# A change to a kernel

A Trainium2 kernel in raw Bass. Each change is traced through the code before it is run; then its result is given, and at the end why.

## The inputs

From the reference program:

~~~python
D_MODEL = 1024
BATCH = 1
SEQ = 1024
DEPTH = 1
HEAD_DIM = 64
MIX_WIDTH = D_MODEL
RWKV_WIDTH = 3 * D_MODEL // 8
LRU_WIDTH = D_MODEL // 4
SBA_WIDTH = MIX_WIDTH - RWKV_WIDTH - LRU_WIDTH
RWKV_HEADS = RWKV_WIDTH // HEAD_DIM
LRU_BLOCKS = LRU_WIDTH // HEAD_DIM
SBA_HEADS = SBA_WIDTH // HEAD_DIM
DECAY_RANK = 64
ICLR_RANK = 64
GATE_RANK = 128
RWKV_GN_EPS = 64e-5
CONV_WIDTH = 4
LRU_C = 8.0
SBA_BLOCK = 128
RWKV_COLS = 3 * RWKV_WIDTH + DECAY_RANK + ICLR_RANK + GATE_RANK
LRU_COLS = 2 * LRU_WIDTH
SBA_COLS = 3 * SBA_WIDTH
IN_COLS = RWKV_COLS + LRU_COLS + SBA_COLS
N_EXPERTS = 16
N_GROUPS = 4
EXPERTS_PER_GROUP = N_EXPERTS // N_GROUPS
TOP_K = 2
D_EXPERT = 512
MOE_BLOCK = 256
ALPHA = (2.0 * DEPTH) ** 0.25
BETA = (8.0 * DEPTH) ** -0.25
LN_EPS = 1e-5
RMS_EPS = 1e-6
kernel_name = 'hymba_rwkv7_rglru_stickbreak_grouped_moe'
~~~

The reference program's inputs, by name, type and shape:

~~~text
x: float32 [1, 1024, 1024]
w_in: float32 [1, 1024, 3072]
shift_mu: float32 [1, 1408]
rwkv_w0: float32 [1, 384]
rwkv_w_up: float32 [1, 64, 384]
rwkv_a0: float32 [1, 384]
rwkv_a_up: float32 [1, 64, 384]
rwkv_g_up: float32 [1, 128, 384]
rwkv_k_k: float32 [1, 384]
rwkv_k_a: float32 [1, 384]
rwkv_r_k: float32 [1, 384]
rwkv_ln_g: float32 [1, 384]
rwkv_ln_b: float32 [1, 384]
lru_conv_w: float32 [1, 4, 256]
lru_conv_b: float32 [1, 256]
lru_wa: float32 [1, 4, 64, 64]
lru_ba: float32 [1, 256]
lru_wx: float32 [1, 4, 64, 64]
lru_bx: float32 [1, 256]
lru_lambda: float32 [1, 256]
lru_norm_g: float32 [1, 256]
sba_norm_g: float32 [1, 384]
w_out: float32 [1, 1024, 1024]
ln1_g: float32 [1, 1024]
ln1_b: float32 [1, 1024]
ln2_g: float32 [1, 1024]
ln2_b: float32 [1, 1024]
router_w: float32 [1024, 16]
router_b: float32 [16]
exp_w_gate: float32 [1, 16, 1024, 512]
exp_w_up: float32 [1, 16, 1024, 512]
exp_w_down: float32 [1, 16, 512, 1024]
~~~

## The kernel

This version passes the check below. Parts that the changes do not touch are left out, as marked.

~~~python
import math
from contextlib import ExitStack
import concourse.bass as bass
from concourse import mybir
F32 = mybir.dt.float32
BF16 = mybir.dt.bfloat16
I32 = mybir.dt.int32
U32 = mybir.dt.uint32
U8 = mybir.dt.uint8
ALU = mybir.AluOpType
ACT = mybir.ActivationFunctionType
AX = mybir.AxisListType
D = 1024
S = 1024
P = 128
NT = S // P
KT = D // P
RW_W, LRU_W, SBA_W = 384, 256, 384
HD = 64
C = 64
NPAIR = RW_W // P
RW_T, LRU_T, SBA_T = 11, 4, 6
RW_END = LRU_T + RW_T
CT = RW_T + LRU_T + SBA_T
V_COL = CT * P
IN_COLS = V_COL + SBA_W
HB = 512
# ... lines 28 to 33 left out
ROWS = S + P
NPE = E_N // 2
MAXR = 2 * S // C + NPE
def wait(e, sem, v):
    if v > 0:
        e.wait_ge(sem, v)
def layer_kernel(nc, t, out):
    ctx = ExitStack()
    with ctx:
        def sb(name, shape, dt=F32):
            return ctx.enter_context(nc.sbuf_tensor(name, shape, dt))
        def sem(name):
            return ctx.enter_context(nc.semaphore(name))
# ... lines 47 to 54 left out
        restart = sb("restart", [P, S], BF16)
# ... lines 56 to 60 left out
        pc = sb("pc", [P, NPAIR, S // C])
        carry = sb("carry", [P, 2])
        RK = sb("RK", [P, RW_T + 6, S])
        RW = RK[:, 0:RW_T, :]
        KB = RK[:, RW_T:RW_T + 6, :]
        YT = sb("YT", [P, KT, S])
        SQ = sb("SQ", [P, 9, S])
        XS = sb("XS", [P, 12, S])
        TT = sb("TT", [P, 3, S])
        SV = SQ[:, 6:9, :].rearrange("p a b -> p (a b)").rearrange("p (n c) -> p n c", c=SBA_W)
# ... lines 71 to 75 left out
        V_MU = vcol(RW_T)
        V_W0, V_A0, V_KK, V_KA, V_RK, V_LNG, V_LNB, V_SG = [vcol(3) for _ in range(8)]
        V_CW, V_CB, V_BA, V_BX, V_LAM, V_LG = vcol(8), vcol(2), vcol(2), vcol(2), vcol(2), vcol(2)
        V_L1G, V_L1B = vcol(KT), vcol(KT)
        V_LAST = nvec[0]
        V_NMU, V_NKA = vcol(RW_T), vcol(3)
        V_C, V_NC, V_L1 = vcol(2), vcol(2), vcol(2)
        assert nvec[0] <= 96
        def v1(i):
            return vec[:, i:i + 1]
        PS = [ctx.enter_context(nc.psum_tensor(f"PS{i}", [P, 2 * HB], F32)) for i in range(4)]
        s_const = sem("consts_loaded")
        s_derived = sem("derived_consts_dve")
# ... lines 89 to 100 stand in the diff
        s_pt, s_pu, s_pw, s_pf = [sem(f"delta_{x}_in_psum") for x in ("inverse", "inverse_transposed", "wy", "fh")]
        s_pj, s_ps = [sem(f"delta_{x}_in_psum") for x in ("jg", "state")]
        s_px = sem("inverse_start_in_psum")
        s_ks = sem("keys_turned_pool")
        s_mk, s_tok, s_zc, s_m1 = [sem(f"delta_{x}") for x in ("products_masked", "rows_copied", "z_copied", "level_copied")]
        s_wy, s_hf, s_jg, s_st, s_so = [sem(f"delta_{x}") for x in ("wy_copied", "fh_added", "jg_copied", "state", "out")]
# ... lines 107 to 116 left out
        s_acc, s_put, s_gc = sem("sums_initialized"), sem("scatter_tokens_picked"), sem("block_gate_picked")
        s_hot, s_idp, s_idx, s_x1d = [sem(x) for x in ("dispatch_one_hots", "tokens_in_psum", "block_tokens", "x1_stored")]
        s_pick = sem("block_tokens_picked")
        s_third = [sem(f"weight_thirds_loaded{k}") for k in range(5)]
        s_xg, s_xgp, s_ta, s_td = sem("block_rows"), sem("block_transposed"), sem("xgT_act"), sem("xgT_dve")
        s_g1, s_u1, s_si, s_hd = sem("gate_in_psum"), sem("up_in_psum"), sem("silu_done"), sem("hidden_done")
# ... lines 123 to 129 stand in the diff
        s_init = sem("identities_set")
        s_tl, s_ul = sem("inverse_level"), sem("inverse_transposed_level")
        s_bz, s_bx, s_bv = sem("z_in_psum"), sem("attn_transposed"), sem("attn_v_in_psum")
        s_bc = sem("attn_carry_kept")
        s_bd, s_ba, s_bt, s_bo = sem("attn_dve"), sem("attn_act"), sem("attnT_copied"), sem("attn_out_copied")
# ... lines 135 to 143 left out
        def proj_sp(e):
            for ct in range(CT):
                if ct >= 4:
                    wait(e, s_pp, ct - 3)
                e.dma_start(XS[:, 8 + ct % 4, :], t["w_in"][ct]).then_inc(s_w[ct % 4], 16)
                if ct == 0:
                    for kt in range(KT):
                        e.dma_start(XS[:, kt, :], t["xT"][kt]).then_inc(s_x[kt], 16)
# ... lines 152 to 170 stand in the diff
                        m = e.matmul(acc[:, half * HB:(half + 1) * HB], XS[:, 8 + n % 4, kt * P:(kt + 1) * P],
                                     XS[:, kt, half * HB:(half + 1) * HB], start=kt == 0, stop=kt == KT - 1)
            else:
                i = n - CT
                if i == 0:
                    for k in range(1, 4):
                        wait(e, s_w[k], 16 * (CT // 4 + 1))
                wv = XS[:, 9:12, :].rearrange("p a b -> p (a b)").rearrange("p (k c) -> p k c", k=KT)
                for kt in range(KT):
                    m = e.matmul(acc[:, 0:SBA_W], XS[:, kt, i * P:(i + 1) * P], wv[:, kt, :],
                                 start=kt == 0, stop=kt == KT - 1)
            m.then_inc(s_pp, 1)
        def proj_act(e, n):
            wait(e, s_pp, n + 1)
            if n < LRU_T:
                e.copy(YT[:, 3 + n, :], PS[n % 2][:, :]).then_inc(s_pe, 1)
            elif n < RW_END:
                r = n - LRU_T
                wait(e, s_derived, 1)
                e.activation(RW[:, r, :], PS[n % 2][:, :], ACT.Identity, scale=v1(V_NMU + r)).then_inc(s_pa, 1)
            elif n < RW_END + NPAIR:
                e.mul(SQ[:, n - RW_END, :], PS[n % 2][:, :], HD ** -0.5).then_inc(s_pe, 1)
            elif n < CT:
                e.copy(SQ[:, n - RW_END, :], PS[n % 2][:, :]).then_inc(s_pe, 1)
            else:
                e.copy(SV[:, n - CT, :], PS[n % 2][:, 0:SBA_W]).then_inc(s_pe, 1)
        def proj_dve(e, r):
            wait(e, s_pa, r + 1)
            e.scalar_tensor_tensor(RW[:, r, 1:S], PS[(r + LRU_T) % 2][:, 0:S - 1], v1(V_MU + r), RW[:, r, 1:S],
                                   ALU.mult, ALU.add).then_inc(s_pd, 1)
# ... lines 201 to 203 left out
        def lru_bufs(u):
            return KB[:, 3 * u, :], KB[:, 3 * u + 1, :], KB[:, 3 * u + 2, :], TT[:, u, :], YT[:, 3 + u, :], YT[:, 5 + u, :]
        def lru_dve(e, u):
            A, B, Cc, Dd, G, X = lru_bufs(u)
            n = [u * LD]
            def step(ins):
                ins.then_inc(s_ld, 1)
                n[0] += 1
# ... lines 212 to 218 stand in the diff
                own()
                step(e.scalar_tensor_tensor(A[:, back:S], X[:, 0:S - back], v1(V_CW + 2 * (3 - back) + u),
                                            A[:, back:S], ALU.mult, ALU.add))
            yield
            wait(e, s_la, u * LA + 1)
            own()
            step(e.tensor_scalar(B, B, 0.044715, 1.0, ALU.mult, ALU.add))
            own()
            step(e.tensor_tensor(B, B, G, ALU.mult))
            wait(e, s_la, u * LA + 2)
            own()
            step(e.scalar_tensor_tensor(G, B, 1.0, G, ALU.add, ALU.mult))
            wait(e, s_la, u * LA + 4)
            own()
            step(e.tensor_tensor(Dd, Dd, A, ALU.mult))
# ... lines 234 to 236 left out
            step(e.tensor_scalar_max(B, B, 2.0 ** -62))
            wait(e, s_la, u * LA + 8)
            own()
            step(e.tensor_tensor(A, X, A, ALU.subtract))
            wait(e, s_la, u * LA + 9)
            own()
            step(e.tensor_tensor(Dd, Dd, A, ALU.mult))
            own()
            step(e.tensor_tensor_scan(A, Cc, Dd, 0.0, ALU.mult, ALU.add))
            own()
            step(e.scalar_tensor_tensor(A, G, 0.5, A, ALU.mult, ALU.mult))
            yield
            wait(e, s_la, u * LA + 12)
            own()
            step(e.scalar_tensor_tensor(G, A, v1(V_LG + u), B, ALU.mult, ALU.mult))
# ... lines 252 to 258 stand in the diff
                wait(e, s_la, u * LA + 1)
                e.activation(B, B, ACT.Tanh, scale=0.7978845608028654).then_inc(s_la, 1)
                wait(e, s_lp, u * LP + 1)
                wait(e, s_la, u * LA + 2)
                e.activation(Cc, PS[2][:, :], ACT.Sigmoid, bias=v1(V_BA + u)).then_inc(s_la, 1)
                wait(e, s_lp, u * LP + 2)
                wait(e, s_la, u * LA + 3)
                e.activation(Dd, PS[3][:, :], ACT.Sigmoid, bias=v1(V_BX + u)).then_inc(s_la, 1)
# ... lines 267 to 269 left out
                e.activation(B, Cc, ACT.Tanh, scale=v1(V_C + u)).then_inc(s_la, 1)
                return
            if part == 2:
                wait(e, s_lp, u * LP + 3)
                wait(e, s_la, u * LA + 10)
                e.activation(B, PS[2][:, :], ACT.Ln, scale=1.0 / HD, bias=consts[:, 0:1]).then_inc(s_la, 1)
                wait(e, s_la, u * LA + 11)
                e.activation(B, B, ACT.Exp, scale=-0.5).then_inc(s_la, 1)
# ... lines 278 to 280 left out
            e.activation(Cc, Cc, ACT.Exp, scale=v1(V_NC + u)).then_inc(s_la, 1)
            wait(e, s_ld, u * LD + 9)
            wait(e, s_la, u * LA + 6)
            e.activation(A, B, ACT.Ln, bias=1.0).then_inc(s_la, 1)
            wait(e, s_la, u * LA + 7)
            e.activation(X, B, ACT.Ln, scale=2.0).then_inc(s_la, 1)
            wait(e, s_ld, u * LD + 10)
            wait(e, s_la, u * LA + 8)
            e.activation(A, A, ACT.Exp, scale=0.5).then_inc(s_la, 1)
            wait(e, s_ld, u * LD + 13)
            wait(e, s_la, u * LA + 9)
            e.activation(B, A, ACT.Square).then_inc(s_la, 1)
        def heads_sum(e, acc, src):
            for half in range(2):
                m = e.matmul(acc[:, half * HB:(half + 1) * HB], head_ones[:, :], src[:, half * HB:(half + 1) * HB],
                             start=True, stop=True)
            return m
        def lru_pe(e, u, part):
            A, B = lru_bufs(u)[0:2]
            if part < 2:
# ... lines 301 to 305 left out
                for half in range(2):
                    for b in range(2):
                        q = slice(b * HD, (b + 1) * HD)
                        m = e.matmul(PS[2 + part][q, half * HB:(half + 1) * HB], lru_w[q, part, u, :],
                                     A[q, half * HB:(half + 1) * HB], start=True, stop=True)
# ... lines 311 to 313 left out
            heads_sum(e, PS[2], B).then_inc(s_lp, 1)
        RD, RA, RP = 14, 8, 4
        def rw_bufs(g):
            T = [TT[:, i, :] for i in range(3)] if g != 1 else [YT[:, 5 + i, :] for i in range(3)]
            return T + [KB[:, g, :], KB[:, 3 + g, :], YT[:, g, :], RW[:, g, :], RW[:, 3 + g, :], RW[:, 6 + g, :]]
        def rw_pre_act(e):
            wait(e, s_pd, RW_T)
            e.activation(RW[0:HD, 9, :], RW[0:HD, 9, :], ACT.Tanh)
            e.activation(RW[:, 10, :], RW[:, 10, :], ACT.Sigmoid).then_inc(s_ra, 1)
        def rw_act(e, g, part):
            T1, T2, T3, K, B, Y, r, k, v = rw_bufs(g)
            a0, d0, p0 = g * RA + 1, g * RD, g * RP
            if part == 0:
# ... lines 327 to 332 left out
                e.activation(T1, PS[2][:, :], ACT.Sigmoid, bias=v1(V_W0 + g)).then_inc(s_ra, 1)
                wait(e, s_rp, p0 + 2)
                wait(e, s_ra, a0 + 1)
                e.activation(T3, PS[3][:, :], ACT.Sigmoid, bias=v1(V_A0 + g)).then_inc(s_ra, 1)
                wait(e, s_ra, a0 + 2)
                e.activation(Y, k, ACT.Square, scale=v1(V_KK + g)).then_inc(s_ra, 1)
                return
            if part == 2:
                wait(e, s_rd, d0 + 7)
                wait(e, s_ra, a0 + 6)
                e.activation(T3, T2, ACT.Exp, scale=-DECAY).then_inc(s_ra, 1)
                wait(e, s_ra, a0 + 7)
                e.activation(T2, T2, ACT.Exp, scale=DECAY).then_inc(s_ra, 1)
                return
            exp_ln(e)
            wait(e, s_rd, d0 + 1)
            wait(e, s_ra, a0 + 3)
            e.activation(Y, Y, ACT.Ln, scale=2.0 ** 16).then_inc(s_ra, 1)
            wait(e, s_ra, a0 + 4)
            e.activation(Y, Y, ACT.Exp, scale=-0.5, bias=consts[:, 1:2]).then_inc(s_ra, 1)
            wait(e, s_rd, d0 + 3)
            wait(e, s_ra, a0 + 5)
            e.activation(T1, T1, ACT.Exp, scale=-DECAY).then_inc(s_ra, 1)
        def rw_dve(e, g):
            T1, T2, T3, K, B, Y, r, k, v = rw_bufs(g)
            a0, d0, p0 = g * RA + 1, g * RD, g * RP
            n = [d0]
# ... lines 360 to 371 left out
            step(e.tensor_tensor(T1, T2, T1, ALU.subtract))
            wait(e, s_ra, a0 + 5)
            own()
            step(e.scalar_tensor_tensor(K, k, v1(V_KK + g), Y, ALU.mult, ALU.mult))
            own()
            step(e.tensor_tensor(B, K, T3, ALU.mult))
            own()
            step(e.tensor_scalar(T3, T3, v1(V_KA + g), v1(V_NKA + g), ALU.mult, ALU.add))
# ... lines 380 to 382 left out
            step(e.scalar_tensor_tensor(Y, r, v1(V_RK + g), k, ALU.mult, ALU.mult))
# ... lines 384 to 393 left out
            step(e.tensor_copy(pc[:, g, :], T3[:, C - 1:S:C]))
            wait(e, s_ra, a0 + 8)
            own()
            step(e.tensor_tensor(B, B, T2, ALU.mult))
            own()
            step(e.tensor_tensor(k, k, T2, ALU.mult))
        def rw_pe(e, g, part):
            T1, T2, T3, K, B, Y, r, k, v = rw_bufs(g)
            a0, d0 = g * RA + 1, g * RD
            if part == 0:
# ... lines 404 to 406 left out
                else:
                    wait(e, s_rd, d0 - RD + 10)
                for rows, acc in ((slice(0, HD), PS[2]), (slice(HD, P), PS[3])):
                    for half in range(2):
                        m = e.matmul(acc[:, half * HB:(half + 1) * HB], w_up[rows, g * P:(g + 1) * P],
                                     RW[rows, 9, half * HB:(half + 1) * HB], start=True, stop=True)
                    m.then_inc(s_rp, 1)
            elif part == 1:
                wait(e, s_ra, a0 + 3)
                heads_sum(e, PS[2], Y).then_inc(s_rp, 1)
            else:
                wait(e, s_rd, d0 + 8)
                heads_sum(e, PS[3], Y).then_inc(s_rp, 1)
        s_iota = sem("iotas_by_pool")
        ip = TT[:, 0, 0:P].bitcast(I32)
        jf = TT[:, 0, P:2 * P].bitcast(I32)
        xr = TT[:, 0, 2 * P:3 * P].bitcast(I32)
        xrf, dff, m1, m2 = [TT[:, 0, (3 + i) * P:(4 + i) * P] for i in range(4)]
# ... lines 425 to 436 left out
        def masks_dve(e):
# ... lines 438 to 444 left out
            for i, x in enumerate((1e-6, 8 * math.log(2.0), 64e-5, 1e-5)):
                ins = e.memset(consts[:, i:i + 1], x)
            step(ins)
            step(e.memset(restart[:, 0:S:C], 0.0))
# ... lines 449 to 456 left out
            step(e.tensor_tensor(dff, jf, ip, ALU.subtract))
# ... lines 458 to 470 left out
            e.tensor_scalar(vec[:, V_NMU:V_NMU + RW_T], vec[:, V_MU:V_MU + RW_T], -1.0, 1.0, ALU.mult, ALU.add)\
                .then_inc(s_derived, 1)
# ... lines 473 to 478 left out
        def lam_act(e):
# ... lines 480 to 483 left out
            e.activation(a, a, ACT.Exp, scale=-1.0).then_inc(s_lamc, 1)
# ... lines 485 to 487 left out
        XF = XS[:, :, :].rearrange("p a b -> p (a b)")
# ... lines 489 to 504 left out
        Eb = [lay(S) for _ in range(2)]
        ATb = [lay(S) for _ in range(2)]
        assert off[0] <= 12 * S
# ... lines 508 to 517 left out
        def mats_pool(e):
            for b in range(NB):
                tk, _ = tile_of(b)
                wait(e, s_rd, RD * NPAIR)
                if b == 0:
                    wait(e, s_pp, CT + NT)
                wait(e, s_pk, 3 * b)
                dec = pc[:, :, 2 * b:2 * b + 2].rearrange("p g (c o) -> p g c o", o=1).broadcast_to([P, NPAIR, 2, C])
                for k, src in enumerate((KB[:, 3:6, tk], RW[:, 3:6, tk])):
                    e.tensor_tensor(BKC[:, k, :, :].rearrange("p g (c t) -> p g c t", c=2),
                                          src.rearrange("p g (c t) -> p g c t", c=2), dec, ALU.mult)
                for g, h, to in ((0, slice(0, P), KS[:, 0, :]), (1, DIAG[0], KS[DIAG[0], 1, :])):
                    ins = e.tensor_copy(to.rearrange("p (c t) -> p c t", c=2),
# ... lines 531 to 555 left out
        def in_quarters(e, acc, product):
            for g, h, n, c, r, q in QUARTERS:
                to, left, right = product(g, h, n, c, r, q)
                ins = e.matmul(acc[to, 3 * n * C:(3 * n + 1) * C], left, right, start=True, stop=True)
# ... lines 560 to 594 left out
        def mats_pe(e, b):
# ... lines 596 to 600 left out
            for g in range(NPAIR):
                for k, left in enumerate((KB[:, 3 + g, :], RW[:, 3 + g, :])):
                    for hh, h in enumerate(DIAG):
                        for c, r in enumerate(DIAG):
                            e.matmul(PS[2 + hh][r, g * 4 * C + k * P:g * 4 * C + (k + 1) * P], left[h, ck[c]],
                                     RK[h, g:g + RW_T + 1:RW_T, ck[c]], start=True, stop=True)
            for g in range(NPAIR):
                for hh, h in enumerate(DIAG):
                    for c, r in enumerate(DIAG):
# ... lines 610 to 618 left out
            def rows(g, bank):
                for k, src in enumerate((KS[:, g, :] if g < 2 else KB[:, g, tk], RW[:, 6 + g, tk], BKC[:, 0, g, :], BKC[:, 1, g, :])):
# ... lines 621 to 664 left out
            for g in range(NPAIR):
                for c, r in enumerate(DIAG):
                    for hh, h in enumerate(DIAG):
# ... lines 668 to 671 left out
            corners = [(c, r, hh, h) for c, r in enumerate(DIAG) for hh, h in enumerate(DIAG)]
# ... lines 673 to 689 left out
        def mats_act(e, b):
            yield
            def rows(g, bank):
                wait(e, s_pk, 3 * b + g + 1)
                e.copy(BUF[:, g, KK:KKC + 1, :], RB(bank).rearrange("p (k c) -> p k c", k=4)).then_inc(s_tok, 1)
            def level(lv):
                wait(e, s_pm, b * NM1 + lv)
                e.copy(blocks(M1), spread(PS[2 + lv % 2])).then_inc(s_m1, 1)
# ... lines 698 to 702 left out
            for lv in range(2, LEVELS):
# ... lines 704 to 707 left out
                if lv == LEVELS - 1:
                    wait(e, s_pz, b + 1)
                    e.copy(BUF[:, :, KZ, :].rearrange("p g (h c) -> p g h c", h=2),
# ... lines 711 to 715 left out
            e.copy(JG[:, :, :], PS[3][:, :].rearrange("p (c x) -> p c x", c=2)[:, :, 0:2 * GC]).then_inc(s_wy, 1)
            yield
            wait(e, s_pj, b + 1)
            e.copy(JG[:, :, :], PS[3][:, :].rearrange("p (c x) -> p c x", c=2)[:, :, 0:2 * GC]).then_inc(s_jg, 1)
            yield
        def mats_dve(e, b):
# ... lines 722 to 734 left out
            for hh, h in enumerate(DIAG):
# ... lines 736 to 763 left out
            e.tensor_tensor(HF[:, :, :, C:P], fh[:, :, :, C:P], RW[:, 0:NPAIR, tk].rearrange("p g (c t) -> p c g t", c=2),
# ... lines 765 to 769 left out
        def side_by_side(mats, piece, beside, e, b, lead=0):
# ... lines 771 to 774 left out
            for k, _ in enumerate(mats(e, b)):
# ... lines 776 to 780 left out
        ITEMS = [(half, g) for half in range(2) for g in range(NPAIR)]
        def item(j):
            half, g = ITEMS[j]
            t = slice(half * HB, (half + 1) * HB)
            return g, t, KB[:, g, t], YT[:, g, t], TT[:, 1, (j % 2) * HB:(j % 2 + 1) * HB], RB(j % 2), RB(2 + j % 2)
# ... lines 786 to 791 left out
        def rnorm_gates(e, j):
            g, t, O, Y, x, bank, squares = item(j)
            wait(e, s_f1d, j + 1)
            e.matmul(bank, g_up[:, g * P:(g + 1) * P], RW[:, 10, t], start=True, stop=True).then_inc(s_fg, 1)
# ... lines 796 to 804 left out
        def rnorm_root(e, j):
            g, t, O, Y, x, bank, squares = item(j)
            wait(e, s_fq, j + 1)
            e.activation(x, squares, ACT.Ln, scale=1.0 / HD, bias=consts[:, 2:3]).then_inc(s_fb, 1)
            wait(e, s_fb, 2 * j + 1)
            e.activation(x, x, ACT.Exp, scale=-0.5).then_inc(s_fb, 1)
# ... lines 811 to 814 left out
        def rnorm_finish(e, j):
# ... lines 816 to 818 left out
            e.scalar_tensor_tensor(O, O, v1(V_LNG + g), x, ALU.mult, ALU.mult).then_inc(s_f2d, 1)
            wait(e, s_f2d, j + 1)
            e.scalar_tensor_tensor(Y, O, v1(V_LNB + g), Y, ALU.add, ALU.add).then_inc(s_f3d, 1)
# ... lines 822 to 824 left out
        Rl = TT[:, 0, :]
# ... lines 826 to 836 left out
        BETA2 = two(TT[:, 1, :])
        carried = [sum(1 + (x[4] - x[3] == P) for x in SPANS[:u] if not x[6]) for u in range(NU + 1)]
        heads = [(hh, slice(hh * HD, (hh + 1) * HD)) for hh in range(2)]
        def sba_pe(e, j):
            step = j % KINDS
            u = j // KINDS - (2, 3, 2, 0, 2)[step]
            if not 0 <= u < NU:
                return
# ... lines 845 to 851 stand in the diff
                    ins = e.matmul(Z[:, hh, 0:w], SQ[h, g, i * P:(i + 1) * P], SQ[h, 3 + g, lo:hi],
                                   start=True, stop=True)
                ins.then_inc(s_bz, 1)
                return
            if step in (0, 2):
                hh = step // 2
# ... lines 858 to 863 left out
            half = (len(tiles) + 1) // 2
# ... lines 865 to 868 left out
            for k in (range(half) if step == 4 else range(half, len(tiles))):
# ... lines 870 to 876 left out
        def sba_turned(e, u, hh):
            if 0 <= u < NU:
# ... lines 879 to 881 left out
                e.copy(AT2[u % 2][:, hh, 0:w], PS[1][:, 0:w]).then_inc(s_bt, 1)
        def sba_act(e, j):
# ... lines 884 to 891 left out
            if step == 2 and last:
                wait(e, s_bv, u + 1)
                e.copy(YT[:, 5 + g, i * P:(i + 1) * P], PS[1][:, HB + (i % 4) * P:HB + (i % 4 + 1) * P])\
                 .then_inc(s_bo, 1)
            if step == 3:
                wait(e, s_bz, u + 1)
                if u == 0:
                    wait(e, s_pp, CT + NT)
                wait(e, s_bx, 2 * (u - 1) if u > 1 else 0)
                e.activation(E2[u % 2][:, :, 0:w], Z[:, :, 0:w], ACT.Sigmoid, scale=-1.0).then_inc(s_ba, 1)
# ... lines 902 to 943 left out
        SN = [(TT[:, 2, :], PS[0]), (TT[:, 1, :], PS[0]), (TT[:, 2, :], PS[1])]
        def snorm_square(e, g):
# ... lines 946 to 950 left out
            e.activation(SN[g][0], YT[:, 5 + g, :], ACT.Square).then_inc(s_ns, 1)
        def snorm_root(e, g):
            x, sums = SN[g]
            wait(e, s_np, g + 1)
            e.activation(x, sums[:, :], ACT.Ln, scale=1.0 / HD, bias=consts[:, 0:1]).then_inc(s_na, 1)
            wait(e, s_na, 2 * g + 1)
            e.activation(x, x, ACT.Exp, scale=-0.5).then_inc(s_na, 1)
        def snorm_pe(e, g):
            x, sums = SN[g]
# ... lines 960 to 962 left out
            heads_sum(e, sums, x).then_inc(s_np, 1)
# ... lines 964 to 984 left out
        def snorm_dve(e, g):
            wait(e, s_na, 2 * g + 2)
            e.scalar_tensor_tensor(YT[:, 5 + g, :], YT[:, 5 + g, :], v1(V_SG + g), SN[g][0], ALU.mult, ALU.mult)\
                .then_inc(s_nd, 1)
        WO = [SQ[:, i, :] for i in (5, 6, 7, 0, 3, 1, 4, 2)]
        XR = [KB[:, i, :] for i in (3, 4, 5, 0, 1, 2)]
        LN1 = [SQ[:, 8, :], TT[:, 2, :]]
        LN2 = [XS[:, 0, :], XS[:, 1, :]]
        X1 = RW[:, 0:NT, :]
        X1T = TT[:, 0, :]
        RX = RW[:, 8:11, :].rearrange("p a b -> p (a b)")
# ... lines 996 to 1001 left out
        rt_w = small(KT * E_N)
        rt_b = small(E_N)
        rt_bias, rt_sums, rt_const = small(KT * E_N), small(2 * E_N), small(2 * E_N)
# ... lines 1005 to 1018 left out
        NORM_D, NORM_A = 6, 3
# ... lines 1020 to 1023 left out
        def out_residual(e, i):
            d0 = NORM_D * i
# ... lines 1026 to 1031 left out
            wait(e, s_n1d, d0 + 1)
            for half in range(2):
                ins = e.bn_stats(st[:, 6 * half:6 * half + 6], x[:, half * HB:(half + 1) * HB])
            ins.then_inc(s_n1d, 1)
            wait(e, s_n1d, d0 + 2)
# ... lines 1037 to 1055 left out
        def out_root_act(e, i):
            m, d0, a0 = mv[:, i, :], NORM_D * i, NORM_A * i
            wait(e, s_n1d, d0 + 3)
            e.activation(m[:, 2:3], m[:, 1:2], ACT.Ln, bias=consts[:, 3:4]).then_inc(s_n1a, 1)
            wait(e, s_n1a, a0 + 1)
            e.activation(m[:, 2:3], m[:, 2:3], ACT.Exp, scale=-0.5).then_inc(s_n1a, 1)
        def out_norm_act(e, i):
            m, d0, a0 = mv[:, i, :], NORM_D * i, NORM_A * i
            wait(e, s_n1d, d0 + 4)
            wait(e, s_n1a, a0 + 2)
            e.activation(X1[:, i, :], XR[i % 6], ACT.Identity, scale=m[:, 2:3], bias=m[:, 3:4]).then_inc(s_n1a, 1)
        def store_x1(e, i):
            wait(e, s_n1d, NORM_D * (i + 1))
            e.dma_start(x1d[i * P:(i + 1) * P, :], X1[:, i, :]).then_inc(s_x1d, 16)
            if i == 0:
                e.dma_start(x1d[S:ROWS, :], X1[:, i, :]).then_inc(s_x1d, 16)
        def mixed_sp(e):
            for k, kts in enumerate(((3, 4), (5, 6))):
                wait(e, s_bz, NU // NPAIR * (k + 1))
                for kt in kts:
                    e.dma_start(WO[kt], t["w_out"][kt]).then_inc(s_wo, 16)
            wait(e, s_bz, NU)
            wait(e, s_bv, NU)
            for kt in (7, 0, 1, 2):
                e.dma_start(WO[kt], t["w_out"][kt]).then_inc(s_wo2, 16)
# ... lines 1081 to 1102 left out
        def out_pe(e, i, halves=range(2), kts=OUT_KT):
            for half in halves:
                for kt in kts:
                    if i == 0 and half == 0 and kt == OUT_KT[0]:
# ... lines 1107 to 1109 left out
                    if i == 0 and half == 0 and kt == 5:
                        wait(e, s_nd, NPAIR - 1)
                    if i == 0 and half == 0 and kt == 7:
                        wait(e, s_nd, NPAIR)
                        wait(e, s_wo2, 16 * 4)
                    if i == 1 and half == 0 and kt == OUT_KT[0]:
                        wait(e, s_na, 2 * NPAIR)
                    if i >= 2 and half == 0 and kt == OUT_KT[0]:
                        wait(e, s_n1d, NORM_D * (i - 2) + 1)
                    if kt == 0:
                        wait(e, s_f4d, NPAIR if i < NT // 2 else 2 * NPAIR)
                    ins = e.matmul(PS[i % 2][:, half * HB:(half + 1) * HB], YT[:, kt, i * P:(i + 1) * P],
                                   WO[kt][:, half * HB:(half + 1) * HB], start=kt == OUT_KT[0], stop=kt == OUT_KT[-1])
                if kts[-1] == OUT_KT[-1] and half == 1:
# ... lines 1124 to 1239 left out
        def x1_transposes(e, i):
# ... lines 1241 to 1244 left out
            for kt in range(KT):
                ins = e.transpose(PS[2][:, kt * P:(kt + 1) * P], XR[i % 6][:, kt * P:(kt + 1) * P], ident[:, :])
# ... lines 1247 to 1249 left out
        def logits_pe(e, i):
# ... lines 1251 to 1253 left out
            for kt in range(KT):
                ins = e.matmul(raw_logits(i), X1T[:, kt * P:(kt + 1) * P], rt_w[:, kt * E_N:(kt + 1) * E_N],
                               start=kt == 0, stop=kt == KT - 1)
            ins.then_inc(s_lg, 1)
        def logits_act(e, i):
            wait(e, s_x1p, i + 1)
            wait(e, s_lg, i)
            e.copy(X1T, PS[2][:, :]).then_inc(s_x1t, 1)
        def router_weights_dve(e):
            by_kt = lambda x: x.rearrange("p (k e) -> p k e", e=E_N)
            wait(e, s_rc, 16 * 4)
            e.tensor_tensor(by_kt(rt_bias), by_kt(rt_w), over(vec[:, V_L1B:V_L1B + KT], E_N), ALU.mult).then_inc(s_rtw, 1)
            e.wait_ge(s_rtw, 1)
            e.tensor_tensor(by_kt(rt_w), by_kt(rt_w), over(vec[:, V_L1G:V_L1G + KT], E_N), ALU.mult).then_inc(s_rtw, 1)
            e.wait_ge(s_rtw, 2)
            for k, x in enumerate((rt_w, rt_bias)):
# ... lines 1270 to 1301 left out
        ahead_of, holds, weighed = [YT[:, 1, P * k:P * (k + 1)] for k in range(3)]
        pos_i, pos_h = [YT[:, 1, P * k:P * (k + 1)].bitcast(I32) for k in (3, 4)]
# ... lines 1304 to 1306 left out
        row_hot = YT[:, 3, :].bitcast(BF16)
        col_hot = YT[:, 4, 0:2 * NT * NCOL].bitcast(BF16).rearrange("p (k v c) -> p k v c", v=2, c=NCOL)
        in_col = YT[:, 4, 2 * NT * NCOL:3 * NT * NCOL].bitcast(BF16).rearrange("p (k c) -> p k c", c=NCOL)
        gate_hot = YT[:, 2, 0:3 * NT * NCOL].bitcast(BF16).rearrange("p (k v c) -> p k v c", v=3, c=NCOL)
        gate_bf = YT[:, 2, 3 * NT * NCOL:3 * NT * NCOL + 3 * NT].bitcast(BF16).rearrange("p (v k) -> p v k", v=3)
        assert roff[0] <= 3 * S
        def te(x):
            return x.rearrange("p (i e) -> p i e", e=E_N)
        def router_pool(e):
# ... lines 1316 to 1334 left out
            e.iota(row_trash, [[0, 1]], base=S + 1, channel_multiplier=1, allow_small_or_imprecise_dtypes=True)\
# ... lines 1336 to 1341 left out
        def router_dve(e):
# ... lines 1343 to 1351 left out
            TTo(te(lg), te(lg), over(c8[0], E_N), ALU.subtract).then_inc(s_qd, 1)
# ... lines 1353 to 1379 left out
            step(TTo(square(pm), square(k16), turned(k16), ALU.subtract))
# ... lines 1381 to 1388 left out
            for k, oh in enumerate((oh1, oh2)):
# ... lines 1390 to 1413 left out
            step(TTo(r_sta, r_end, rounds, ALU.subtract))
# ... lines 1415 to 1445 left out
            step(TTo(gate_rest, both_gates, gate_bf[:, 0, :], ALU.subtract))
            step(e.tensor_copy(gate_bf[:, 1, :], gate_rest))
            step(TTo(gate_rest, gate_rest, gate_bf[:, 1, :], ALU.subtract))
# ... lines 1449 to 1489 left out
        sums = nc.dram_tensor("sums", (ROWS, D), F32).ap()
        flat = lambda x: x.rearrange("p a b -> p (a b)")
        THIRDS = [[[flat(XS[:, 0:4, :])], [flat(SQ[:, 0:4, :])]],
                  [[flat(XS[:, 4:8, :])], [flat(SQ[:, 4:8, :])]],
                  [[flat(XS[:, 8:12, :])], [flat(KB[:, 0:4, :])]],
                  [[flat(RW[:, 0:4, :])], [flat(RW[:, 4:8, :])]],
                  [[flat(KB[:, 4:6, :]), flat(TT[:, 0:2, :])], [flat(YT[:, 5:8, :]), SQ[:, 8, :]]]]
        FIN = [XS[:, 2, :], XS[:, 3, :], *[SQ[:, i, :] for i in range(4)], KB[:, 4, :], KB[:, 5, :]]
        Xg, XgT, Yb = YT[:, 0, :], YT[:, 1, :], YT[:, 4, :]
        Sg, Hh, HhT = YT[:, 2, 0:HB], YT[:, 2, HB:2 * HB], YT[:, 3, 0:HB]
# ... lines 1500 to 1524 left out
        def moe_sp(e):
            for i in range(4, NT):
                store_x1(e, i)
            for i in range(NT):
                wait(e, s_scaled, i + 1)
                e.dma_start(sums[i * P:(i + 1) * P, :], X1[:, i, :]).then_inc(s_acc, 16)
# ... lines 1531 to 1549 left out
            r = table(e, NPE - 1, MAXR, 1)
            e.wait_ge(s_y1, r + 1)
            e.sem_inc(s_tick[0])
            for k in range(2):
                e.dma_start(LN2[k], t["ln"][2 + k:3 + k, :].broadcast_to([P, D])).then_inc(s_l2, 16)
            total = table(e, NPE, MAXR, NPE)
# ... lines 1556 to 1562 stand in the diff
            e.wait_ge(s_idx, 1)
            e.wait_ge(s_x1d, 16 * (NT + 1))
            e.tensor_copy(cur_tok, block_tok[:, 0:1]).then_inc(s_pick, 1)
            e.wait_ge(s_pick, 1)
            e.indirect_dma_start(Xg, None, x1d, bass.IndirectOffsetOnAxis(cur_tok, 0)).then_inc(s_xg, 16)
            wait(e, s_tab, 1)
            total = table(e, NPE, MAXR, NPE)
            e.wait_ge(s_acc, 16 * NT)
            with e.Fori(1, total + 1) as i:
# ... lines 1572 to 1582 left out
                e.indirect_dma_start(sums, bass.IndirectOffsetOnAxis(put_tok, 0), Yb, None, compute_op=ALU.add)\
                 .then_inc(s_ys, 16)
        def xg_transposes(e, half):
            for kt in range(half * KT // 2, (half + 1) * KT // 2):
                ins = e.transpose(PS[1][:, kt * P:(kt + 1) * P], Xg[:, kt * P:(kt + 1) * P], ident[:, :])
            if half == 1:
                ins.then_inc(s_xgp, 1)
        def two_experts(e, acc, rows, n, at, start, stop):
            for k, r in enumerate(DIAG):
                ins = e.matmul(acc[r, :], rows[:, r], third_cols(n, k, at, HB), start=start, stop=stop)
            return ins
        def moe_pe(e):
# ... lines 1595 to 1597 left out
            for half in range(2):
                xg_transposes(e, half)
            e.wait_ge(s_tab, 1)
            def body(i, pair):
# ... lines 1602 to 1606 left out
                for kt in range(KT):
                    ins = two_experts(e, PS[0][:, 0:HB], XgT[:, kt * P:(kt + 1) * P], n, kt * E_F, kt == 0, kt == KT - 1)
                ins.then_inc(s_g1, 1)
                e.wait_ge(s_third[(n + 1) % 5], third_loaded(n + 1))
                for kt in range(KT):
                    ins = two_experts(e, PS[0][:, HB:2 * HB], XgT[:, kt * P:(kt + 1) * P], n + 1, kt * E_F, kt == 0,
                                      kt == KT - 1)
# ... lines 1614 to 1632 left out
                for half in range(2):
                    for f in range(FT):
                        if half == 0 and f == 2:
                            e.wait_ge(s_hta, i + 2)
                        ins = two_experts(e, PS[3][:, half * HB:(half + 1) * HB], HhT[:, f * P:(f + 1) * P], n + 2,
                                          f * D + half * HB, f == 0, f == FT - 1)
# ... lines 1639 to 1642 left out
        def moe_act(e):
# ... lines 1644 to 1646 left out
            e.copy(XgT[:, 0:HB], PS[1][:, 0:HB]).then_inc(s_ta, 1)
            def body(i):
# ... lines 1649 to 1653 left out
                e.copy(HhT[:, 2 * P:4 * P], PS[2][:, HB:HB + 2 * P]).then_inc(s_hta, 1)
                e.wait_ge(s_xgp, i + 3)
                e.copy(XgT[:, 0:HB], PS[1][:, 0:HB]).then_inc(s_ta, 1)
# ... lines 1657 to 1659 left out
                e.activation(Yb[:, 0:HB], PS[3][:, 0:HB], ACT.Copy, scale=cur_gate).then_inc(s_ya, 1)
# ... lines 1661 to 1683 left out
                e.wait_ge(s_y1, i + 2)
                e.wait_ge(s_ys, i * 16 + 16)
                e.tensor_scalar_mul(Yb[:, HB:2 * HB], PS[3][:, HB:2 * HB], cur_gate).then_inc(s_yd, 1)
            with all_rounds(e) as i:
                body(i)
        BY_DVE = 3
# ... lines 1690 to 1696 stand in the diff
            wait(e, s_f1, 2 * i + 1)
# ... lines 1698 to 1704 stand in the diff
            e.mul(m[:, 0:1], m[:, 3:4], 1.0 / D).then_inc(s_f2, 1)
            wait(e, s_f2, 3 * n + 2)
            e.activation(spare, x, ACT.Square, scale=-1.0, bias=m[:, 0:1], accum_out=m[:, 1:2]).then_inc(s_f2, 1)
        def final_root(e, i):
            m = mv[:, i, :]
# ... lines 1710 to 1713 left out
            e.activation(m[:, 2:3], m[:, 1:2], ACT.Ln, scale=1.0 if i < BY_DVE else 1.0 / D, bias=consts[:, 3:4])\
             .then_inc(s_n2a, 1)
            wait(e, s_n2a, 2 * i + 1)
            e.activation(m[:, 2:3], m[:, 2:3], ACT.Exp, scale=-0.5).then_inc(s_n2a, 1)
        def final_apply(e, i):
            x, m = FIN[i], mv[:, i, :]
            wait(e, s_n2a, 2 * (i + 1))
            e.scalar_tensor_tensor(x, x, m[:, 0:1], LN2[0], ALU.subtract, ALU.mult).then_inc(s_f3, 1)
# ... lines 1722 to 1735 left out
        def final_sp(e):
            for i in range(NT):
                wait(e, s_f4, i + 1)
                e.dma_start(out[0, i * P:(i + 1) * P, :], FIN[i]).then_inc(s_out, 16)
            e.wait_ge(s_out, 16 * NT)
        @block.sync
        def _(e):
            proj_sp(e)
            mixed_sp(e)
            moe_sp(e)
            final_sp(e)
# ... lines 1747 to 1752 stand in the diff
        LRU_AT = [LRU_T + 3 * u for u in range(2)]
        RW_AT = [RW_END + 2 * g for g in range(NPAIR)]
        PE_AFTER, ACT_AFTER, LRU_DVE_AFTER = {}, {RW_END - 1: [(rw_pre_act,)]}, {}
        for u, n in enumerate(LRU_AT):
            PE_AFTER[n] = [(lru_pe, u, 0), (lru_pe, u, 1)]
            PE_AFTER[n + 2] = [(lru_pe, u, 2)]
            for part in range(3):
                ACT_AFTER[n + part] = [(lru_act, u, part)]
                LRU_DVE_AFTER[n + part] = u
        for g, n in enumerate(RW_AT):
            for part in range(3):
                late = 2 if part == 2 and n + part >= CT else 0
                PE_AFTER.setdefault(n + part + late, []).append((rw_pe, g, part))
                ACT_AFTER.setdefault(n + part, []).append((rw_act, g, part))
# ... lines 1767 to 1776 stand in the diff
            router_act(e)
            moe_act(e)
            exp_ln(e)
            final_act(e)
# ... lines 1781 to 1795 stand in the diff
                side_by_side(mats_dve, sba_dve, beside_dve, e, b, LEAD)
            after_delta_dve(e)
            router_dve(e)
            moe_dve(e)
# ... lines 1800 to 1809 stand in the diff
            router_pe(e)
            moe_pe(e)
def lay_out(inputs, np):
    f = {k: np.asarray(v) for k, v in inputs.items()}
    tiles = lambda a: a.reshape(-1, P).T
    vecs = [tiles(f[k]) for k in ("shift_mu", "rwkv_w0", "rwkv_a0", "rwkv_k_k", "rwkv_k_a", "rwkv_r_k", "rwkv_ln_g",
                                  "rwkv_ln_b", "sba_norm_g", "lru_conv_w", "lru_conv_b", "lru_ba", "lru_bx",
                                  "lru_lambda", "lru_norm_g", "ln1_g", "ln1_b")]
    w = f["w_in"][0].reshape(KT, P, IN_COLS)
    lru = np.stack([f[k][0].reshape(2, 2, HD, HD) for k in ("lru_wa", "lru_wx")])
    order = [*range(RW_T, RW_END), *range(RW_T), *range(RW_END, CT)]
    a = {
        "x": f["x"][0],
        "xT": f["x"][0].T.reshape(KT, P, S),
        "w_in": w[:, :, :V_COL].reshape(KT, P, CT, P).transpose(2, 1, 0, 3).reshape(CT, P, D)[order],
        "w_v": w[:, :, V_COL:].transpose(1, 0, 2).reshape(P, KT * SBA_W),
# ... lines 1826 to 1828 left out
        "lru_w": lru.transpose(2, 3, 0, 1, 4).reshape(P, 2, 2, HD),
        "w_out": f["w_out"][0].reshape(KT, P, D),
        "ln": np.stack([f[k][0] for k in ("ln1_g", "ln1_b", "ln2_g", "ln2_b")]),
        "router_w": f["router_w"].reshape(KT, P, E_N).transpose(1, 0, 2).reshape(P, KT * E_N),
# ... lines 1833 to 1838 left out
def kernel(**inputs):
# ... lines 1840 to 1846 left out
    out = nc.dram_tensor("out", (1, S, D), F32, kind="ExternalOutput").ap()
# ... lines 1848 to 1850 left out
~~~

## The check

Each version is built for the chip and then run in the instruction-level simulator with its race detector on. The run must end, and the outputs must be finite and agree with the reference within bounds. A version can fail by a data race, a semaphore race, a deadlock, NaN or inf, wrong values, a read of memory that it has not written, or a refusal by the build. The simulator fills memory that was never written with NaN and refuses most reads of bytes that still belong to an earlier tile. The race detector takes semaphore waits and drains, with what follows from them, as order. Queue order serves between TensorE's matmuls and transposes, except in the row-tile case below; on another engine it does not order a compute instruction's write after an earlier compute instruction's read, whatever the distance. It also counts as data races, when nothing orders them, two engines on one PSUM bank and 32-partition quadrant, reads included; two matmuls from different row tiles of one tiling mode into one bank and quadrant; and two Pool instructions in which different Q7 cores both read or both write the same 16 partitions, the cores being counted from each operand's start partition. A wait on an engine's compute instruction covers its earlier compute instructions. Most reads of SBUF or PSUM bytes last written under another tensor's name are refused, padding included.

## Change 1, to the kernel above

~~~diff
--- before.py
+++ after.py
@@ -89,12 +89,14 @@
         s_lamc = sem("lambda_steps_act")
         s_masks = sem("masks_built_pool")
         s_masksd = sem("masks_built_dve")
-        s_x = [sem(f"x_loaded{i}") for i in range(NT)]
+        s_x = [sem(f"x_or_sums_loaded{i}") for i in range(NT)]
         s_w = [sem(f"w_in_loaded{i}") for i in range(4)]
         s_pp = sem("proj_in_psum")
         s_pa = sem("shift_kept_by_act")
         s_pd = sem("shift_done_by_dve")
         s_pe = sem("proj_copied_by_act")
+        s_ts, s_ss = sem("x_sums_dve"), sem("weight_sums_pool")
+        s_mp, s_me, s_md = sem("quarter_products_in_psum"), sem("quarters_copied_act"), sem("quarters_added_dve")
         s_ld, s_la, s_lp = sem("lru_dve"), sem("lru_act"), sem("lru_pe")
         s_rd, s_ra, s_rp = sem("rwkv_dve"), sem("rwkv_act"), sem("rwkv_pe")
         s_pq, s_pk, s_pz, s_pm = [sem(f"delta_{x}_in_psum") for x in ("products", "rows", "z", "level")]
@@ -123,7 +125,6 @@
         s_htp, s_htd, s_y1 = sem("hidden_transposed"), sem("hiddenT_copied"), sem("down_in_psum")
         s_hd2, s_htp2, s_hta = sem("hidden_done_2"), sem("hidden_transposed_2"), sem("hiddenT_copied_2_act")
         s_ya, s_yd, s_ys = sem("y_act"), sem("y_dve"), sem("y_stored")
-        s_gt = [sem(f"sums_loaded{i}") for i in range(NT)]
         s_tick = [sem("sp_passed_wait"), sem("pool_passed_wait")]
         s_l2, s_n2a, s_out, s_scaled = sem("norm2_consts"), sem("norm2_act"), sem("out_stored"), sem("x1_scaled")
         s_f1, s_f2, s_f3, s_f4 = [sem(f"norm2_{x}") for x in ("moments_dve", "moments_act", "times_gain", "plus_bias")]
@@ -152,19 +153,135 @@
             for k in range(1, 4):
                 wait(e, s_pp, CT - 4 + k)
                 e.dma_start(XS[:, 8 + k, :], t["w_v"][:, (k - 1) * S:k * S]).then_inc(s_w[k], 16)
+        FIRST_PAIR, PAIRS, WHOLE = 2, 6, 2
+        XSUM = [SQ[:, 2 * i:2 * i + 2, :].rearrange("p a b -> p (a b)").rearrange("p (k c) -> p k c", k=4) for i in range(4)]
+        XQ = {(j, k): XS[:, 4 * j:4 * j + 4, k * HB:(k + 1) * HB] for j in range(2) for k in range(2)}
+        WSUM = YT[:, 0:3, :].rearrange("p a b -> p (a b)").rearrange("p (s i c) -> p s i c", s=2, i=3)
+        def weights_of(p):
+            n = FIRST_PAIR + 2 * p
+            a, b = [XS[:, 8 + (n + i) % 4, :] for i in range(2)]
+            s1, s2, s4 = [WSUM[:, p % 2, i, :] for i in range(3)]
+            return n, a[:, 0:HB], a[:, HB:S], b[:, 0:HB], b[:, HB:S], s1, s2, s4
+        def pair_rows(p):
+            n = FIRST_PAIR + 2 * p
+            return (YT[:, 3 + n, :], YT[:, 4 + n, :]) if n < LRU_T else (YT[:, 7, :], TT[:, 2, :])
+        def x_sums(e):
+            for kt in range(KT):
+                wait(e, s_x[kt], 16)
+            e.tensor_tensor(XSUM[0], XQ[0, 1], XQ[0, 0], ALU.subtract).then_inc(s_ts, 1)
+            wait(e, s_ts, 1)
+            e.tensor_tensor(XSUM[1], XQ[1, 1], XSUM[0], ALU.subtract).then_inc(s_ts, 1)
+            e.tensor_tensor(XSUM[2], XQ[1, 1], XQ[0, 1], ALU.subtract).then_inc(s_ts, 1)
+            wait(e, s_ts, 2)
+            e.tensor_tensor(XSUM[3], XQ[1, 0], XSUM[1], ALU.subtract).then_inc(s_ts, 1)
+        def weight_sums(e, p):
+            n, a1, a2, b1, b2, s1, s2, s4 = weights_of(p)
+            for i in range(2):
+                wait(e, s_w[(n + i) % 4], 16 * ((n + i) // 4 + 1))
+            if p >= 2:
+                wait(e, s_pp, n - 2)
+            e.tensor_tensor(s1, b1, b2, ALU.add).then_inc(s_ss, 1)
+            wait(e, s_ss, 4 * p + 1)
+            e.tensor_tensor(s2, s1, a1, ALU.subtract).then_inc(s_ss, 1)
+            wait(e, s_ss, 4 * p + 2)
+            e.tensor_tensor(b1, a1, b1, ALU.subtract).then_inc(s_ss, 1)
+            e.tensor_tensor(s4, a2, s2, ALU.subtract).then_inc(s_ss, 1)
+        def quarter(p, i):
+            q = 7 * p + i
+            return PS[q // 2 % 2][:, q % 2 * HB:(q % 2 + 1) * HB]
+        def pair_pe(e, p, after):
+            n, a1, a2, b1, b2, s1, s2, s4 = weights_of(p)
+            def product(i, left, right):
+                for k in range(4):
+                    m = e.matmul(quarter(p, i), left[:, k * P:(k + 1) * P], right[:, k, :], start=k == 0, stop=k == 3)
+                return m
+            wait(e, s_pe, 1)
+            wait(e, s_md, 7 * (p - 1) + 3)
+            for i in range(2):
+                wait(e, s_w[(n + i) % 4], 16 * ((n + i) // 4 + 1))
+            product(0, a1, XQ[0, 0]).then_inc(s_mp, 1)
+            wait(e, s_ts, 4)
+            wait(e, s_ss, 4 * (p + 1))
+            wait(e, s_md, 7 * (p - 1) + 5)
+            product(1, s2, XSUM[1]).then_inc(s_mp, 1)
+            after(n)
+            wait(e, s_pe, 2)
+            wait(e, s_md, 7 * (p - 1) + 6)
+            product(2, a2, XQ[1, 0]).then_inc(s_mp, 1)
+            wait(e, s_md, 7 * p)
+            product(3, b1, XSUM[2]).then_inc(s_mp, 1)
+            after(n + 1)
+            wait(e, s_me, p + 1)
+            product(4, s1, XSUM[0]).then_inc(s_mp, 1)
+            wait(e, s_md, 7 * p + 1)
+            product(5, b2, XSUM[3]).then_inc(s_pp, 1)
+            wait(e, s_md, 7 * p + 2)
+            product(6, s4, XQ[1, 1]).then_inc(s_pp, 1)
+        def pair_act(e, p, after):
+            n, r = FIRST_PAIR + 2 * p, FIRST_PAIR + 2 * p - LRU_T
+            A, B = pair_rows(p)
+            wait(e, s_mp, 5 * p + 1)
+            wait(e, s_pd, r)
+            e.copy(A[:, 0:HB], quarter(p, 0)).then_inc(s_me, 1)
+            after(n)
+            after(n + 1)
+            if r >= 0:
+                wait(e, s_derived, 1)
+                wait(e, s_md, 7 * (p + 1))
+                for i, x in enumerate((A, B)):
+                    e.activation(RW[:, r + i, :], x, ACT.Identity, scale=v1(V_NMU + r + i)).then_inc(s_pa, 1)
+        def pair_dve(e, p, after):
+            n, r = FIRST_PAIR + 2 * p, FIRST_PAIR + 2 * p - LRU_T
+            A, B = pair_rows(p)
+            d0 = 7 * p
+            def add(to, i, other):
+                e.tensor_tensor(to, quarter(p, i), other, ALU.add).then_inc(s_md, 1)
+            after(n)
+            wait(e, s_me, p + 1)
+            wait(e, s_mp, 5 * p + 2)
+            add(A[:, HB:S], 1, A[:, 0:HB])
+            wait(e, s_mp, 5 * p + 3)
+            wait(e, s_md, d0 + 1)
+            add(A[:, 0:HB], 2, A[:, 0:HB])
+            wait(e, s_mp, 5 * p + 4)
+            wait(e, s_pd, r)
+            add(B[:, 0:HB], 3, A[:, HB:S])
+            wait(e, s_mp, 5 * p + 5)
+            wait(e, s_md, d0 + 3)
+            add(B[:, HB:S], 4, B[:, 0:HB])
+            add(A[:, HB:S], 4, A[:, HB:S])
+            after(n + 1)
+            wait(e, s_pp, n + 1)
+            wait(e, s_md, d0 + 5)
+            add(B[:, 0:HB], 5, B[:, 0:HB])
+            wait(e, s_pp, n + 2)
+            add(A[:, HB:S], 6, A[:, HB:S])
+            if r >= 0:
+                for i, x in enumerate((A, B)):
+                    wait(e, s_pa, r + i + 1)
+                    e.scalar_tensor_tensor(RW[:, r + i, 1:S], x[:, 0:S - 1], v1(V_MU + r + i), RW[:, r + i, 1:S],
+                                           ALU.mult, ALU.add).then_inc(s_pd, 1)
+        def pair_at(n):
+            p = (n - FIRST_PAIR) // 2
+            return p if (n - FIRST_PAIR) % 2 == 0 and 0 <= p < PAIRS else None
+        def paired(n):
+            return FIRST_PAIR <= n < FIRST_PAIR + 2 * PAIRS
         def proj_free(e, n):
-            if n >= 2:
-                m = n - 2
-                if LRU_T <= m < RW_END:
-                    wait(e, s_pd, m - LRU_T + 1)
-                else:
-                    wait(e, s_pe, m + 1 if m < LRU_T else m - RW_T + 1)
+            m = n - 2
+            if paired(m):
+                wait(e, s_md, 7 * PAIRS - 1)
+            elif LRU_T <= m < RW_END:
+                wait(e, s_pd, m - LRU_T + 1)
+            elif m >= RW_END:
+                wait(e, s_pe, m - RW_END + WHOLE + 1)
         def proj_pe(e, n):
             proj_free(e, n)
             acc = PS[n % 2]
             if n < CT:
                 wait(e, s_w[n % 4], 16 * (n // 4 + 1))
                 for half in range(2):
+                    if half and paired(n - 2):
+                        wait(e, s_md, 7 * PAIRS)
                     for kt in range(KT):
                         if n == 0 and half == 0:
                             wait(e, s_x[kt], 16)
@@ -212,7 +329,8 @@
                 return n[0]
             def own():
                 wait(e, s_ld, n[0])
-            wait(e, s_pe, LRU_T)
+            wait(e, s_pe, WHOLE)
+            wait(e, s_md, 7)
             own()
             step(e.tensor_scalar(A, X, v1(V_CW + 2 * 3 + u), v1(V_CB + u), ALU.mult, ALU.add))
             for back in range(1, 4):
@@ -252,7 +370,8 @@
         def lru_act(e, u, part):
             A, B, Cc, Dd, G, X = lru_bufs(u)
             if part == 0:
-                wait(e, s_pe, LRU_T)
+                wait(e, s_pe, WHOLE)
+                wait(e, s_md, 7)
                 wait(e, s_la, u * LA + 0)
                 e.activation(B, G, ACT.Square).then_inc(s_la, 1)
                 wait(e, s_ld, u * LD + 6)
@@ -845,7 +964,7 @@
             n, g, i, lo, hi, first, last = SPANS[u]
             tiles = range(lo // P, hi // P)
             if step == 3:
-                wait(e, s_pe, LRU_T + SBA_T + NT)
+                wait(e, s_pe, WHOLE + SBA_T + NT)
                 wait(e, s_ba, BA * u)
                 w = hi - lo
                 for hh, h in heads:
@@ -1556,7 +1675,7 @@
             e.wait_ge(s_ys, total * 16 + 16)
             e.sem_inc(s_tick[0])
             for i in range(NT):
-                e.dma_start(FIN[i], sums[i * P:(i + 1) * P, :]).then_inc(s_gt[i], 16)
+                e.dma_start(FIN[i], sums[i * P:(i + 1) * P, :]).then_inc(s_x[i], 16)
         def moe_pool(e):
             e.wait_ge(s_scaled, 1)
             e.dma_start(sums[S:ROWS, :], X1[:, 0, :]).then_inc(s_ys, 16)
@@ -1690,7 +1809,7 @@
         spare = SQ[:, 4, :]
         def final_moments_dve(e, i):
             x, st, m = FIN[i], stats[:, i % 2, :], mv[:, i, :]
-            wait(e, s_gt[i], 16)
+            wait(e, s_x[i], 32)
             for half in range(2):
                 ins = e.bn_stats(st[:, 6 * half:6 * half + 6], x[:, half * HB:(half + 1) * HB])
             ins.then_inc(s_f1, 1)
@@ -1698,7 +1817,7 @@
             e.bn_aggr(m[:, 0:2], st).then_inc(s_f1, 1)
         def final_moments_act(e, i):
             x, m, n = FIN[i], mv[:, i, :], i - BY_DVE
-            wait(e, s_gt[i], 16)
+            wait(e, s_x[i], 32)
             wait(e, s_f2, 3 * n)
             e.activation(spare, x, ACT.Identity, accum_out=m[:, 3:4]).then_inc(s_f2, 1)
             wait(e, s_f2, 3 * n + 1)
@@ -1747,6 +1866,8 @@
         @block.gpsimd
         def _(e):
             masks_pool(e)
+            for p in range(PAIRS):
+                weight_sums(e, p)
             mats_pool(e)
             router_pool(e)
             moe_pool(e)
@@ -1767,10 +1888,15 @@
         @block.scalar
         def _(e):
             lam_act(e)
-            for n in range(CT + NT):
-                proj_act(e, n)
+            def after(n):
                 for f, *args in ACT_AFTER.get(n, ()):
                     f(e, *args)
+            for n in range(CT + NT):
+                if pair_at(n) is not None:
+                    pair_act(e, pair_at(n), after)
+                elif not paired(n):
+                    proj_act(e, n)
+                    after(n)
             for b in range(NB):
                 side_by_side(mats_act, sba_act, beside_act, e, b)
             after_delta_act(e)
@@ -1781,15 +1907,19 @@
         @block.vector
         def _(e):
             masks_dve(e)
+            x_sums(e)
             lru = [lru_dve(e, u) for u in range(2)]
-            next(lru[0])
-            for r in range(RW_T):
+            def after(n):
+                if n == LRU_AT[0]:
+                    next(lru[0])
+                if n in LRU_DVE_AFTER:
+                    next(lru[LRU_DVE_AFTER[n]], None)
+                if n == LRU_AT[0] + 2:
+                    next(lru[1])
+            for p in range(PAIRS):
+                pair_dve(e, p, after)
+            for r in range(FIRST_PAIR + 2 * PAIRS - LRU_T, RW_T):
                 proj_dve(e, r)
-                u = LRU_DVE_AFTER.get(r + LRU_T)
-                if u is not None:
-                    next(lru[u], None)
-                    if u == 0 and r + LRU_T == LRU_AT[0] + 2:
-                        next(lru[1])
             for g in range(NPAIR):
                 rw_dve(e, g)
             for b in range(NB):
@@ -1800,10 +1930,15 @@
             final_dve(e)
         @block.tensor
         def _(e):
-            for n in range(CT + NT):
-                proj_pe(e, n)
+            def after(n):
                 for f, *args in PE_AFTER.get(n, ()):
                     f(e, *args)
+            for n in range(CT + NT):
+                if pair_at(n) is not None:
+                    pair_pe(e, pair_at(n), after)
+                elif not paired(n):
+                    proj_pe(e, n)
+                    after(n)
             for b in range(NB):
                 side_by_side(mats_pe, sba_pe, beside_pe, e, b)
             after_delta_pe(e)
~~~

### Trace

1. Hunks in order.
- Semaphores: `s_x` is renamed and reused later; `s_ts, s_ss, s_mp, s_me, s_md` are added (five); the eight `s_gt` go.
- Projection: column tiles n = 2..13 become six pairs of seven half-K products. Buffers: SQ rows 0-7 (`XSUM`), YT rows 0-2 (`WSUM`), YT 5-7, TT 2, XS slots 8-11, and four PSUM banks in PS[0], PS[1].
- `proj_free`, `proj_pe`: new release counts at n = 14, 15 and after.
- `lru_dve`, `lru_act`: `s_pe` WHOLE plus `s_md` 7.
- `sba_pe`: `WHOLE + SBA_T + NT`.
- Final loads: `s_x[i]`, awaited at 32.
- Pool, ACT, DVE and PE loops: pairs, on ACT, DVE and PE with `after`.

2. Algebra. The weights are [[a1,a2],[b1,b2]] over [[X00,X01],[X10,X11]].
- s1=b1+b2, s2=s1-a1, b1:=a1-b1, s4=a2-s2.
- T1=X01-X00, T2=X11-T1, T3=X11-X01, and XSUM[3]=X10-T2.
- Products: P0=a1X00, P1=s2T2, P2=a2X10, P3=(a1-b1)T3, P4=s1T1, P5=b2(X10-T2), P6=s4X11.

`pair_dve` forms U2=P1+P0, A left=P2+P0, U3=P3+U2, B right=P4+U3, U4=P4+U2, B left=U3+P5, A right=U4+P6. These are Winograd's identities, with P5's sign folded into XSUM[3]. All of it is fp32, so only rounding changes.

3. Shapes. XSUM[i] is 2×1024 elements as 4×512, and XQ is 4×512. WSUM is 3072 = 2·3·512. A left slice is 128 wide and a moving slice 512, so each output is one bank. `add` has one PSUM and one SBUF input; Pool touches only SBUF. Every operand starts at partition 0, so Q7 shares and quadrants agree.

4. Is a PSUM quarter rewritten before its reader ends? The bank is (7p+i) mod 4, so the earlier owner is four products back.
- p=0: products 0,1 use PS[0] after `wait(e, s_pe, 1)`; products 2,3 use PS[1] after `s_pe` 2.
- p=1: product 0 (q=7) follows q=3, awaited at md 3; product 1 follows q=4, whose two readers end at md 5; product 2 follows q=5 at md 6; product 3 follows q=6 at md 7.
- Within a pair: product 4 follows product 0, read by ACT, at `s_me` p+1; product 5 waits 7p+1; product 6 waits 7p+2.
- p=5: q=35..41 ends with q=40,41 in PS[0] and 38,39 in PS[1].
- n=14 waits md 41 for half 0 and 42 for half 1, exactly q=40 and q=41. n=15 waits 41, past the md 40 that ends q=39. n=16 waits `s_pd` 11, and n=17 waits `s_pe` 3.

Owners that these waits do not order are in different banks, so no collision remains.

5. DVE hazards without queue order. add 2 overwrites A left, read by add 1: `wait(e, s_md, d0 + 1)`. The second add 4 overwrites A right, read by add 3: d0+3 is awaited. add 5 overwrites B left, read by the first add 4, and add 6 reads U4: d0+5 covers both. Across pairs, ACT's copy into YT 7 and DVE's add 3 into TT 2 wait `s_pd` r. At p=2 this is 2, when both shift reads of p=1 are done; ACT's reads precede through `s_pa`. add 1 of p=2 follows ACT's copy through `s_me`.

6. Pool. s1 reads b1 and is awaited (4p+1) before b1 is replaced in place; s2 is awaited (4p+2) before s4 reads it. PE waits 4(p+1) before product 1, and product 0 needs only a1, which nobody changes. Slot p%2 is rewritten after `s_pp` n-2: at p=2 that is 4, product 6 of p=0.

7. Does the SP queue overwrite weights early? ct=6 waits `s_pp` 3, after product 5 of p=0; a was read by products 0 and 2 earlier on PE, and Pool's read of a2 precedes product 1. ct=7 waits 4, after b2's read. For p=2 the loads need 3 and 4, and Pool needs 4, so no cycle. Each `s_w` load follows its predecessor's readers.

8. Can `after` deadlock? DVE's p=1 calls `after(4)`: the lru[0] convolution, then the next segment. PE reaches its `after(4)` after product 1 of p=1 (md 5 met), ACT after mp 6. All need only md 7 of p=0. The danger is `after(5)`: if DVE there reached `wait(e, s_la, u * LA + 12)`, ACT would stand at `wait(e, s_md, 7 * (p + 1))` = 14, which DVE increments later.

9. The segment borders decide it. Two yields are printed; lines 234-236 are left out. Steps are conv 1-4, then 5,6,7, Dd 8, and `tensor_scalar_max` 9, since ACT's `Ln` of B waits 9; so those three lines hold no step. The old schedule has one initial `next` and three at n=4,5,6, matching three ACT parts, which fits a third yield there, though it is unseen. The printed lines therefore do not establish a cycle. With that border, `after(5)` needs la 5, 8, 9, which ACT's `after(4)` and `after(5)` give before the md 14 wait.

10. Following that reading:
- p=2: DVE `after(6)` waits la 12. ACT needs mp 11 and pd 2, already given; PE's part 2 follows product 1, needing md 12. ACT's `after(7)` waits DVE's u=1 step 6, in DVE's `after(7)` after mp 15. PE's `after(7)` precedes product 4 and needs the u=1 convolution, run in DVE's `after(6)`.
- p=3: `after(8)` pairs ACT part 1 with the DVE segment; PE's `after(9)` needs la from it, then product 4 gives mp 20 and DVE reaches `after(9)`.

No loop closes.

11. Counts. `s_pe`: n=0,1 and 15..28 make 16 = WHOLE+6+8. `s_pa` and `s_pd` reach 10 by pairs and 11 at n=14, where `proj_dve` runs r=10. `s_pp` still reaches 29. `s_x` is 16, then 32.

12. Borrowed bytes. SQ 0 is overwritten by ACT at n=15 after `s_pp` 16, past all PE reads. YT 0-2 become Y after `s_rp`, also later on PE. TT 2 becomes T3 after `s_pd` 11. Earlier use in masks or lambda lines is left out; printed scratch is in TT 0.

13. Forecast: it should pass. The riskiest new access is n=14's second half over q=41, closed by `wait(e, s_md, 7 * PAIRS)`. The remaining doubt is the unseen border in `lru_dve`, where a hang would be the failure.

Verdict before the run: it passes the check (chance of passing: 85 in 100).

### Result

The version passed the check. It also gave the right result on a Trainium2 chip.

## Why change 1 passed

A near version deadlocked:

~~~text
DeadlockException: Deadlock detected!
simulate(): machine quiescent with 9 timeline(s) still parked — deadlock:
  Core 0: DVE waits for an instruction of its own.
  The program has branches, so an instruction said to be still to come may never run.
  Core 0: DVE is stuck at I-2712 (TensorScalarPtr, kernel.py:335): lru_dve (Sem126) is 13 and must be >= 14. DVE I-2712 (TensorScalarPtr, kernel.py:335) would add 1, but DVE is stuck at it; 14 more instructions would add to it.
[cut]
~~~

From that version to this one:

~~~diff
--- before.py
+++ after.py
@@ -1913,8 +1913,8 @@
                 if n == LRU_AT[0]:
                     next(lru[0])
+                if n in LRU_DVE_AFTER:
+                    next(lru[LRU_DVE_AFTER[n]], None)
                 if n == LRU_AT[0] + 2:
                     next(lru[1])
-                if n in LRU_DVE_AFTER:
-                    next(lru[LRU_DVE_AFTER[n]], None)
             for p in range(PAIRS):
                 pair_dve(e, p, after)
~~~

The tightest place is DVE's `after(6)`, where the two `lru_dve` generators meet. Both count on `s_ld`. The u=1 generator starts from `n = [u * LD]`, and its first `own()` waits for that many increments. Counting the printed steps gives 14 per u: four in the convolution, nine more up to the last printed yield, then the final write of `G`.

On entry to `after(6)` the u=0 generator has made 13. In the passing order, `next(lru[LRU_DVE_AFTER[n]], None)` issues its fourteenth before `next(lru[1])` issues the wait for 14.

The near version has these two swapped. Its message matches: DVE is stuck at a `TensorScalarPtr`, `lru_dve` "is 13 and must be >= 14", and "14 more instructions would add to it". With the stuck one that is 15 = 28 - 13. The missing increment is behind the waiting instruction on the same queue. The rule comes from code and message: a wait on an in-order queue cannot be met by a later instruction of that queue.

The other new risk, bank reuse, is covered by the `s_md` and `s_me` waits, and for the first pair's first four products by the `s_pe` waits. This version also gave the right result on the chip.

The trace in hindsight. The forecast was right. Step 4's bank reuse recounts: q=40 ends at md 41, q=41 at 42, q=39 at 40. Steps 8 to 10 carried the deadlock question and tied DVE's segments to ACT and PE. They omitted one link: step 10 places the u=1 convolution in "DVE's after(6)" without checking that its first `own()` needs u=0's fourteenth increment, so the order of the two `next` calls there went untested.

Steps 9 and 10 rested on left-out lines, a third yield inferred from the old schedule. The near run's value 13 supports it: with only two yields, `s_ld` would already be 14 on entry to `after(6)`. The doubt about that border is settled. Step 12 also left masks and lambda lines unseen; the check found no fault there.

To carry over. When instructions of two generators are interleaved on one engine's queue and share a counting semaphore, check at each meeting point that every increment the second one's first wait needs has already been issued.
